# A change to a kernel

A Trainium2 kernel in raw Bass. Each change is traced through the code before it is run; then its result is given, and at the end why.

## The inputs

From the reference program:

~~~python
D_MODEL = 1024
BATCH = 1
SEQ = 256
DEPTH = 2
GRID_W = 64
CTX_LEN = 256
D_FF = 2816
CONV_WIDTH = 31
CONV_PAD = (CONV_WIDTH - 1) // 2
N_Q_HEADS = 16
N_KV_HEADS = 4
HEAD_DIM = 64
WINDOW = 128
BLOCK = 128
ROPE_BASE = 10000.0
NORM_EPS = 1e-6
N_MOD = 9
N_CONV_LAYERS = (DEPTH + 1) // 2
N_ATTN_LAYERS = DEPTH // 2
Q_DIM = N_Q_HEADS * HEAD_DIM
KV_DIM = N_KV_HEADS * HEAD_DIM
N_HEADS = D_MODEL // HEAD_DIM
MOBA_HEADS = N_HEADS // 2
DIL_HEADS = N_HEADS - MOBA_HEADS
MOBA_BLOCK = 256
MOBA_TOPK = 3
MOBA_QCHUNK = 16
DIL_PAIRS = ((128, 1), (512, 4), (2048, 16))
DIL_BLOCK = 128
NSA_HEADS = N_HEADS
NSA_GROUPS = 4
NSA_HPG = NSA_HEADS // NSA_GROUPS
NSA_CMP_LEN = 32
NSA_CMP_STRIDE = 16
NSA_CMP_HIDDEN = 2 * HEAD_DIM
NSA_SEL_BLOCK = 64
NSA_SEL_TOPN = 16
NSA_WINDOW = 512
NSA_WIN_BLOCK = 128
NSA_QCHUNK = 32
NSA_FORCE = 1.0e6
REL_BUCKETS = 32
REL_MAX_DIST = 2048
FFN_HIDDEN = -((-8 * D_MODEL) // (3 * 256)) * 256
PLE_DIM = 256
N_EVEN = (DEPTH + 1) // 2
def setup_inputs(seed=0):
    out = dict(first_inputs(seed))
    for name, value in second_inputs(seed + 1).items():
        if name != "x":
            out[name + "_2"] = value
    return out
def setup_inputs(seed=0):
    import zlib
    import numpy as np
    out = dict(_drawn_inputs(seed))
    spreads = {}
    factors = {'conv_pw1_b': 8.0,
     'conv_dw_b': 5.316,
     'conv_ln_b': 7.179,
     'conv_pw2_b': 4.038,
     'attn_sink': 8.0,
     'norm_mix_2': 8.0,
     'norm_ffn_2': 5.176,
     'norm_ple_2': 200.0,
     'qn_moba_2': 8.0,
     'kn_moba_2': 8.0,
     'qn_dil_2': 8.0,
     'kn_dil_2': 8.0,
     'qn_nsa_2': 8.0,
     'kn_cmp_2': 100.314,
     'kn_slc_2': 8.0,
     'kn_win_2': 8.0,
     'cmp_k_pos_2': 8.0,
     'cmp_k_b1_2': 64.0,
     'cmp_k_b2_2': 187.564,
     'cmp_v_pos_2': 24.371,
     'cmp_v_b1_2': 200.0,
     'cmp_v_b2_2': 64.0}
    for name, (base, spread) in spreads.items():
        noise = np.random.default_rng([zlib.crc32(name.encode()), seed]).standard_normal(out[name].shape)
        drawn = base * np.exp(spread * noise) if base else spread * noise
        out[name] = jnp.asarray(drawn.astype(out[name].dtype))
    for name, factor in factors.items():
        out[name] = (out[name] * factor).astype(out[name].dtype)
    return out
~~~

## The kernel

This version passes the check below. Parts that the changes do not touch are left out, as marked.

~~~python
from contextlib import ExitStack
import numpy as np
import concourse.bass as bass
from concourse import mybir
F32 = mybir.dt.float32
F32R = mybir.dt.float32r
ALU = mybir.AluOpType
ACT = mybir.ActivationFunctionType
AX = mybir.AxisListType
P = 128
D = 1024
DT = D // P
S = 256
HID = 2816
HT = HID // P
NH, HD, NKV = 16, 64, 4
SLAB_K, SLAB_N = 8, 256
SLAB = SLAB_K * SLAB_N
# ... lines 19 to 37 left out
def line_tables():
    m = np.arange(384)
    d = 255 - m
    hot = (rel_bucket(d)[None, :] == np.arange(32)[:, None]) & (d >= 0)[None, :]
# ... lines 42 to 50 left out
def rope_tables():
# ... lines 52 to 57 left out
    scale = HD ** -0.5
# ... lines 59 to 86 left out
VCOL = {}
_at = 0
for _name, _n in VECTORS:
    VCOL[_name] = _at
    _at += _n
NVEC = _at
NCONST = 4 * P + 2 * NCMP + 4
class Stage:
    def __init__(self, kind, slabs=0, T=S, mod=None, layer=0, ada=0, gate=None, how=None, gain=None, what=None):
        self.kind, self.slabs, self.T, self.mod, self.layer = kind, slabs, T, mod, layer
        self.ada, self.gate, self.how, self.gain, self.what = ada, gate, how, gain, what
def ffn_stages(layer, tokens, ada=0, mod=None):
    return [Stage("up", 22 + ada, T=tokens, ada=ada), Stage("down", 12, T=tokens, mod=mod)]
def make_plan():
    st = [Stage("start"), Stage("ada", 10)]
    both = 2 * S
# ... lines 103 to 137 left out
def plan_with_counts():
    at = dict(up=0, rs=0, add=0, n=0, m=0, u=0, h=0, sq=0, sum=0, std=0, g=0, q=0, att=0, qk=0)
    plan = make_plan()
    made, before = 0, None
    for st in plan:
        st.made = made
        st.add0, st.up0, st.rs0 = at["add"], at["up"], at["rs"]
        st.n0, st.m0, st.g0, st.q0, st.qk0, st.att0 = at["n"], at["m"], at["g"], at["q"], at["qk"], at["att"]
        st.u0, st.h0, st.sq0, st.sum0, st.std0 = at["u"], at["h"], at["sq"], at["sum"], at["std"]
# ... lines 147 to 154 left out
        elif st.kind == "norm":
# ... lines 156 to 159 left out
            at["rs"] += 1
            at["h"] += st.items if st.how != "final" else 0
            made = st.items
        elif st.kind == "conv":
            at["u"] += DT
            at["h"] += DT
            made = DT
        elif st.kind == "att":
            at["att"] += 1
        elif st.kind == "qknorm":
# ... lines 170 to 188 stand in the diff
    return 2 + m // 2
class Steps:
    def __init__(self, eng, sem):
        self.eng, self.sem, self.n, self.dyn = eng, sem, 0, 0
    def done(self, ins):
        ins.then_inc(self.sem, 1)
        self.n += 1
        self.eng.wait_ge(self.sem, self.n + self.dyn)
# ... lines 197 to 205 left out
def across(ap, n, at=1):
    dims = [list(x) for x in ap.ap]
    dims.insert(at, [0, n])
    return bass.AP(ap.tensor, ap.offset, dims)
def build(nc, slabs_d, x_d, vec_d, const_d, w2_d, tab_d, hot_d, rope_d, mask_d, p_d, out_d, stop_after=None):
    plan, NS = plan_with_counts()
    if stop_after is not None:
        end = plan[stop_after]
# ... lines 214 to 219 stand in the diff
        def sb(name, shape, dt=F32, where=ctx):
            return where.enter_context(nc.sbuf_tensor(name, shape, dt))
        def sem(name):
            return ctx.enter_context(nc.semaphore(name))
# ... lines 224 to 226 left out
        raw = sb("raw", [P, 2, SLAB])
        whi = sb("whi", [P, 2, SLAB], F32R)
        wlo = sb("wlo", [P, 2, SLAB], F32R)
        const = sb("const", [P, NCONST])
        vec = sb("vec", [P, NVEC])
        w2 = sb("w2", [P, 256])
        gate_sb = sb("gate_sb", [P, 2, 512])
        prod = sb("prod", [P, 2, 512])
        rs = sb("rs", [P, 2 * S])
# ... lines 236 to 241 left out
        eps = sb("eps", [P, 1])
        tab = sb("tab", [33, NH])
        gb = sb("gb", [P, DT, 2])
        junk = sb("junk", [P, 1])
        junk_act = sb("junk_act", [P, 1])
        spare = sb("spare", [P, 32])
        with ExitStack() as ffn:
            ghi = sb("ghi", [P, HT, 2 * S], F32R, ffn)
            glo = sb("glo", [P, HT, 2 * S], F32R, ffn)
# ... lines 251 to 256 stand in the diff
            diag_hi = sb("diag_hi", [P, 2 * BLOCK, len(PE_TILES), P], F32R, cv)
            diag_lo = sb("diag_lo", [P, 2 * BLOCK, len(PE_TILES), P], F32R, cv)
            uhi = sb("uhi", [P, 2 * len(PE_TILES), SP_], F32R, cv)
            ulo = sb("ulo", [P, 2 * len(PE_TILES), SP_], F32R, cv)
# ... lines 261 to 298 left out
        ones = const[:, 2 * P:3 * P]
# ... lines 300 to 302 left out
        sq = gate_sb
        ub2 = ubuf[:, :, :, :].rearrange("p a s t -> p (a s) t")
        ub = prod[:, :, :].rearrange("p a (b c) -> p (a b) c", c=S)
        acc = ctx.enter_context(nc.psum_tensor("acc", [P, 2, 2, 512], F32))
        Mod = ctx.enter_context(nc.psum_tensor("Mod", [P, 512], F32))
# ... lines 308 to 313 stand in the diff
        lo_ready = sem("lo_ready")
        half_used = sem("half_used")
        slab_used = sem("slab_used")
        acc_free = [sem("acc_free0"), sem("acc_free1")]
        loaded = sem("loaded")
        vec_landed = sem("vec_landed")
        const_landed = sem("const_landed")
        x_landed = sem("x_landed")
# ... lines 322 to 324 left out
        row_ready = sem("row_ready")
        row_turned = sem("row_turned")
# ... lines 327 to 329 left out
        sq_ready = sem("sq_ready")
        sq_added = sem("sq_added")
        sum_done = sem("sum_done")
        std_ready = sem("std_ready")
        rs_ready = sem("rs_ready")
# ... lines 335 to 340 left out
        dve_step = sem("dve_step")
        act_step = sem("act_step")
        lines_ready = sem("lines_ready")
# ... lines 344 to 373 left out
        blk_hi = sem("blk_hi")
        blk_lo = sem("blk_lo")
        vm_landed = sem("vm_landed")
        vm_zero = sem("vm_zero")
# ... lines 378 to 383 stand in the diff
            m = st.m0
            if m:
                eng.wait_ge(acc_free[0], 1 + (m + 1) // 2)
                eng.wait_ge(acc_free[1], 1 + m // 2)
            if st.u0:
                eng.wait_ge(u_ready, st.u0)
# ... lines 390 to 395 stand in the diff
            e = j - PE_TILES[0]
            return acc[:, e // 2, e % 2, :]
        def scaled_row(engine, st, k):
            c, s = place(st, k)
            cols = slice(S * s, S * s + S)
            if st.how == "mod":
                g = mA[:, st.mod, c, s:s + 1]
            elif st.how == "gain":
                g = vec[:, st.gain + c:st.gain + c + 1]
            else:
                g = vec[:, VCOL["final_g"] + c:VCOL["final_g"] + c + 1]
            dst = x[:, c, cols] if st.how == "final" else ub[:, k % 4, :]
            return engine.scalar_tensor_tensor(dst, x[:, c, cols], g, rs[:, cols], ALU.mult, ALU.mult)
        @block.sync
# ... lines 410 to 419 stand in the diff
                sp.dma_start(raw[:, (NS - 1) % 2, :], slabs_d[NS - 1]).then_inc(slab_landed[(NS - 1) % 2], 16)
            x_final(sp, plan[-1])
            sp.dma_start(out_d, x[:, :, 0:S]).then_inc(stored, 16)
            sp.wait_ge(stored, 16)
        @block.gpsimd
        def _(pool):
            nc.gpsimd.memset(eps[:, :], EPS).then_inc(eps_ready, 1)
            nc.gpsimd.memset(tab[:, :], 1.0).then_inc(eps_ready, 1)
# ... lines 428 to 437 left out
            pool.sem_inc(sq_added, 1)
            pool.wait_ge(eps_ready, 3)
            pool.dma_start(tab[0:32, :], tab_d).then_inc(loaded, 16)
            pool.dma_start(hot[:, :], hot_d).then_inc(loaded, 16)
            pool.wait_ge(lines_ready, 2)
            pool.dma_start(lines_d, lines[:, :]).then_inc(lines_done, 16)
# ... lines 444 to 447 left out
            def norm_share(st):
                x_final(pool, st)
                pool.wait_ge(rs_ready, st.rs0 + 1)
                for k in range(1, st.items, 2):
                    if k >= 4:
                        pool.wait_ge(h_ready, st.h0 + k - 3)
                    nc.gpsimd.tensor_tensor(ub[:, k % 4, :], x[:, k, 0:S], rs[:, 0:S], ALU.mult).then_inc(u_pool, 1)
            go, skewed = 0, False
            for st in plan:
                if st.kind == "norm" and st.shared:
                    norm_share(st)
                if st.kind == "down" and not skewed:
                    skewed = True
                    pool.wait_ge(slab_used, st.n0)
                    pool.dma_start(skew_d, bass.AP(lines_d.tensor, 0, [[0, P], [1, NH * 768]])).then_inc(skew_done, 16)
# ... lines 463 to 494 left out
        def _(act):
            step = Steps(act, act_step)
            act.dma_start(vec[:, :], vec_d).then_inc(vec_landed, 16)
            act.dma_start(const[:, :], const_d).then_inc(const_landed, 16)
            act.dma_start(w2[:, :], w2_d).then_inc(const_landed, 16)
# ... lines 500 to 510 stand in the diff
                nc.scalar.activation(spare[:, at:at + 1], eps[:, :], func)
            def start(st):
                act.wait_ge(vec_landed, 16)
                act.wait_ge(eps_ready, 3)
                step.done(nc.scalar.activation(cs[:, :, 0], vec[:, VCOL["c"]:VCOL["c"] + DT], ACT.Silu))
                step.done(nc.scalar.activation(cs[:, :, 1], vec[:, VCOL["c_ctx"]:VCOL["c_ctx"] + DT], ACT.Silu))
# ... lines 517 to 537 stand in the diff
                for first, count, per in ((0, both, 4), (both, 11 - both, 2)):
                    if not count:
                        continue
                    n = st.n0 + 4 * first
                    m = st.m0 + 2 * first
                    with act.Fori(0, count) as i:
                        nc.scalar.activation(junk_act[:, :], eps[:, :], ACT.Silu)
                        if per == 4:
                            ada_row(n, st.q0, i, per)
                            hi(n + 2, i, per)
# ... lines 548 to 559 left out
                        nc.scalar.activation(ghi[:, bass.ds(2 * first + 2 * i, 2), 0:st.T], prod[:, :, 0:st.T],
                                             ACT.Copy).then_inc(g_hi, 1)
            def residual(st):
                ks = st.slabs // 4
                with act.Fori(0, 2) as i:
                    for c in range(2):
                        for kk in range(ks):
                            if kk == ks - 1:
                                m = st.m0 + c
                                act.wait_ge(acc_free[m % 2], freed(m) + i)
                                act.wait_ge(sq_added, st.add0 + c + 1 + 2 * i)
                                nc.scalar.activation(sq[:, :, 0:st.T], x[:, bass.ds(2 * c + 4 * i, 2), 0:st.T],
                                                     ACT.Square).then_inc(sq_ready, 1)
# ... lines 573 to 587 stand in the diff
                    if not st.shared:
                        act.wait_ge(u_ready, st.u0 + k + 1)
                    elif k % 2:
                        act.wait_ge(u_pool, st.up0 + k // 2 + 1)
# ... lines 592 to 595 left out
                    if st.how == "mod":
                        ins = nc.scalar.activation(dst, ub[:, k % 4, :], ACT.Identity,
                                                   bias=mB[:, st.mod, c, s:s + 1])
                    elif k % 2:
                        ins = nc.scalar.activation(dst, ub[:, k % 4, :], ACT.Copy,
                                                   scale=vec[:, st.gain + c:st.gain + c + 1])
# ... lines 602 to 604 left out
            def first_tap(j):
                w, b = VCOL["dw_w"] + CONV_W * j, VCOL["dw_b"] + j
                nc.scalar.activation(v[:, j, :].rearrange("p (s t) -> p s t", s=2), ub2[:, 2 * j:2 * j + 2, 0:S],
                                     ACT.Identity, bias=vec[:, b:b + 1], scale=vec[:, w:w + 1]).then_inc(tap0_ready, 1)
            def u_high(j):
                e = 2 * (j - PE_TILES[0])
                nc.scalar.activation(uhi[:, e:e + 2, :], ub2[:, 2 * j:2 * j + 2, :], ACT.Copy).then_inc(u_split, 1)
            def gated(st, i):
                act.wait_ge(acc_free[(st.m0 + 1) % 2], freed(st.m0 + 1) + i)
            def diagonals(b):
# ... lines 615 to 617 left out
                for t in range(BLOCK * b, min(BLOCK * b + BLOCK, CONV_W)):
                    for e in range(len(PE_TILES)):
                        at = CONV_W * e + t
                        nc.scalar.activation(diag_hi[:, t % (2 * BLOCK), e, :], ident, ACT.Copy,
                                             scale=tap_hi[:, at:at + 1].bitcast(F32))
                        ins = nc.scalar.activation(diag_lo[:, t % (2 * BLOCK), e, :], ident, ACT.Copy,
                                                   scale=tap_lo[:, at:at + 1])
                ins.then_inc(diag_ready, 1)
            def pw1(st):
# ... lines 627 to 629 left out
                for i in range(4):
# ... lines 631 to 639 left out
                    for t in range(2):
                        at = VCOL["pw1_b"] + DT + t + 2 * i
                        ins = nc.scalar.activation(gate_sb[:, t, :], acc[:, st.m0 % 2, t, :], ACT.Sigmoid,
                                                   bias=vec[:, at:at + 1])
# ... lines 644 to 648 left out
            def conv(st):
# ... lines 650 to 655 left out
                for j in PE_TILES:
                    ins = nc.scalar.activation(v[:, j, :], conv_out(j), ACT.Identity,
                                               bias=vec[:, VCOL["dw_b"] + j:VCOL["dw_b"] + j + 1])
                    if j != PE_TILES[0]:
                        ins.then_inc(acc_free[(j - PE_TILES[0]) // 2], 1)
                for c in range(DT):
                    act.wait_ge(d_ready, c + 1)
                    if c >= 2:
                        act.wait_ge(sum_done, st.sum0 + c - 1)
                    nc.scalar.activation(sq[:, c % 2, :], v[:, c, :], ACT.Square).then_inc(sq_ready, 1)
                preload(ACT.Sqrt)
                act.wait_ge(sum_done, st.sum0 + 8)
                nc.scalar.activation(rs[:, :], sums[:, :], ACT.Sqrt, bias=eps[:, 0:1], scale=1.0 / D)\
                    .then_inc(std_ready, 1)
                preload(ACT.Silu)
                for c in range(DT):
# ... lines 672 to 674 left out
                    step.done(nc.scalar.activation(sq[:, c % 2, :], v[:, c, :], ACT.Silu,
                                                   bias=vec[:, VCOL["ln_b"] + c:VCOL["ln_b"] + c + 1]))
                    nc.scalar.activation(hhi[:, c, :], sq[:, c % 2, :], ACT.Copy).then_inc(h_hi, 1)
# ... lines 678 to 690 left out
            def qknorm(st):
                n, m = st.n0, st.m0
                with act.Fori(0, st.slabs // 2) as i:
# ... lines 694 to 699 left out
                    for c in range(2):
                        act.wait_ge(sum_done, st.sum0 + c + 1 + 2 * i)
                        act.wait_ge(qk_done, st.qk0 + c + 1 + 2 * i)
                        nc.scalar.activation(prod[:, c, :], B[1 + c][:, :], ACT.Sqrt, bias=eps[:, 0:1],
                                             scale=1.0 / HD).then_inc(std_ready, 1)
            def vab(st):
                with act.Fori(0, 2) as i:
                    for c in range(2):
                        m = st.m0 + c
                        act.wait_ge(slab_used, st.n0 + c + 1 + 2 * i)
                        nc.scalar.activation(
                            vt[:, :].rearrange("p (a b) -> p a b", a=2)[:, :, bass.ds(512 * i + 256 * c, S)],
                            acc[:, m % 2, :, 0:S], ACT.Copy).then_inc(acc_free[m % 2], 1)
# ... lines 713 to 732 left out
            def cmp_(st):
                for kv in range(2):
                    act.wait_ge(cmp_dve, kv + 1)
                    nc.scalar.activation(bhi[:, kv], blk[:, kv], ACT.Copy).then_inc(blk_hi, 1)
# ... lines 737 to 745 left out
                step.done(nc.scalar.activation(kf, B[1][:, 0:64], ACT.Identity,
                                               bias=vec[:, VCOL["cmp_k_b2"]:VCOL["cmp_k_b2"] + 1]))
                nc.scalar.activation(kcsq[:, :], kf, ACT.Square).then_inc(cmp_act, 1)
# ... lines 749 to 754 left out
                for g in range(NKV):
                    act.wait_ge(cmp_pe, 8 + g)
                    nc.scalar.activation(PcT[:, g, :, :], B[1 + g % 2][:, 0:256], ACT.Copy).then_inc(cmp_act, 1)
# ... lines 758 to 771 left out
            def att(st):
# ... lines 773 to 775 left out
                def exps(u):
                    act.wait_ge(m_ready, A0 + u + 1)
                    sp = stt4[:, u % 4]
                    keys = 512 if st.what == "window" else P * (u % 2 + 1)
                    for s in range(2 if st.what == "nsa" else 1):
                        ins = nc.scalar.activation(sc[:, u % 4, keys * s:keys * (s + 1)],
                                                   sc[:, u % 4, keys * s:keys * (s + 1)], ACT.Exp,
                                                   bias=sp[:, 2 + s:3 + s], accum_out=sp[:, 4 + s:5 + s])
# ... lines 784 to 793 left out
                def out_hi(pair):
                    act.wait_ge(pv_done, 2 + A0 + 4 * pair + 4)
                    nc.scalar.activation(ohi[:, pair, :], acc[:, pair % 2, 0, 0:S], ACT.Copy).then_inc(o_hi, 1)
# ... lines 797 to 825 left out
            for st in plan:
                if st.kind in run:
                    run[st.kind](st)
        @block.vector
        def _(dve):
            step = Steps(dve, dve_step)
            def lo(n, i=0, per=0, halves=(0, 1)):
                if n >= NS:
                    return
# ... lines 835 to 864 stand in the diff
                    M = Mod[:, 144 * st.layer + 2 * tile:144 * st.layer + 2 * tile + 2 * DT]
                    b = VCOL["ada_b"] + 72 * st.layer + tile
                    step.done(nc.vector.tensor_tensor(dst, M.rearrange("p (a b) -> p a b", b=2),
                                                      across(vec[:, b:b + DT], 2, 2), ALU.add))
                if gate is not True:
                    g = VCOL["norm_g"] + DT * (3 * st.layer + st.mod)
                    sums_of(mB[:, st.mod], first)
                    sums_of(mA[:, st.mod], first + DT)
                    step.done(nc.vector.scalar_tensor_tensor(mA[:, st.mod], mA[:, st.mod], 1.0,
                                                             across(vec[:, g:g + DT], 2, 2), ALU.add, ALU.mult))
                if gate is not False:
                    sums_of(mG[:, st.mod], first + 2 * DT)
                    if st.mod != 1:
# ... lines 878 to 886 stand in the diff
                def low(k):
                    c, s = place(st, k)
                    cols = slice(S * s, S * s + S)
                    dve.wait_ge(h_hi, st.h0 + k + 1)
                    if st.how == "mod":
                        ins = nc.vector.scalar_tensor_tensor(hlo[:, c, cols], ub[:, k % 4, :],
                                                             mB[:, st.mod, c, s:s + 1],
                                                             hhi[:, c, cols].bitcast(F32), ALU.add, ALU.subtract)
# ... lines 895 to 914 left out
            def up(st):
                both = st.ada // 2
                for first, count, per in ((0, both, 4), (both, 11 - both, 2)):
# ... lines 918 to 922 left out
                    with dve.Fori(0, count) as i:
# ... lines 924 to 928 left out
                        dve.wait_ge(g_lo, st.g0 + first + 1 + i)
                        nc.vector.tensor_tensor(prod[:, :, 0:T], gate_sb[:, :, 0:T], acc[:, (m + 1) % 2, :, 0:T],
                                                ALU.mult).then_inc(acc_free[(m + 1) % 2], 1)
                        lo(n + per + 1, i, per, (1,))
                        dve.wait_ge(g_hi, st.g0 + first + 1 + i)
# ... lines 934 to 936 left out
            def residual(st):
# ... lines 938 to 950 left out
                with dve.Fori(0, 2) as i:
                    for c in range(2):
                        m = st.m0 + c
                        for kk in range(ks):
                            n = st.n0 + ks * c + kk
                            if kk == ks - 1:
# ... lines 957 to 970 left out
                                dve.wait_ge(sq_ready, st.sq0 + c + 1 + 2 * i)
                                dve.wait_ge(sq_added, st.add0 + c + 1 + 2 * i)
                                nc.vector.tensor_tensor(prod[:, :, 0:st.T], prod[:, :, 0:st.T], sq[:, :, 0:st.T],
                                                        ALU.add).then_inc(sq_added, 1)
                            lo(n + 2, i, 2 * ks)
            def chain(first, last):
                for i in range(first, last):
# ... lines 978 to 987 left out
                    nc.vector.scalar_tensor_tensor(tile, ub2[:, 2 * j:2 * j + 2, t:t + S], vec[:, w:w + 1], tile,
                                                   ALU.mult, ALU.add).then_inc(conv_dve, 1)
# ... lines 990 to 1020 left out
            def conv(st):
# ... lines 1022 to 1026 left out
                for c in range(DT):
                    nc.vector.tensor_tensor(v[:, c, :], v[:, c, :], rs[:, :], ALU.subtract).then_inc(d_ready, 1)
                dve.wait_ge(std_ready, st.std0 + 1)
# ... lines 1030 to 1080 left out
            def cmp_(st):
# ... lines 1082 to 1117 left out
                for q, ncol in ((0, 7), (1, NCMP)):
# ... lines 1119 to 1125 left out
                    nc.vector.tensor_tensor(pc, pc, across(cst[:, 2, :], ncol, 2), ALU.mult).then_inc(cmp_dve, 1)
            def att(st):
                A0 = 32 * st.att0
                win, nsa = st.what == "window", st.what == "nsa"
                nc.vector.memset(junk[:, :], 0.0).then_inc(att_ready, 1)
# ... lines 1131 to 1144 left out
                def biased(u):
                    q, b = u % 2, u % 4
                    sp = stt4[:, b]
# ... lines 1148 to 1150 left out
                    bias = mask[:, q, :] if win else bt[:, u // 2, P * (1 - q):S]
# ... lines 1152 to 1165 left out
                def normalised(u):
                    q, b = u % 2, u % 4
                    sp = stt4[:, b]
# ... lines 1169 to 1198 left out
            def plegate(st):
                for c in range(4):
# ... lines 1201 to 1206 left out
                    nc.vector.tensor_tensor(xx, xx, t, ALU.add).then_inc(acc_free[m % 2], 1)
# ... lines 1208 to 1215 left out
        def _(pe):
# ... lines 1217 to 1224 left out
            def second_half(n, i=0, per=0):
                pe.wait_ge(lo_ready, n + 1 + i * per)
# ... lines 1227 to 1241 left out
            def tokens_of(n, m, count, cols=SLAB_N, i=0, per=0):
                for tt in range(count):
                    o = acc[:, m % 2, tt, 0:cols] if count == 2 else \
                        acc[:, m % 2, tt // 2, SLAB_N * (tt % 2):SLAB_N * (tt % 2) + SLAB_N]
                    for k in range(SLAB_K):
# ... lines 1247 to 1253 left out
                        nc.tensor.matmul(o, hhi[:, k, ks], whi[:, n % 2, a:a + cols], start=(k == 0), stop=False)
                        nc.tensor.matmul(o, hlo[:, k, ks], whi[:, n % 2, a:a + cols], start=False, stop=False)
                        ins = nc.tensor.matmul(o, hhi[:, k, ks], wlo[:, n % 2, a:a + cols], start=False,
                                               stop=(k == SLAB_K - 1))
                return ins
# ... lines 1259 to 1265 stand in the diff
            def ada_slab(n, q, i, per):
                slab_there(n, i, per)
                for k in range(SLAB_K):
                    if k == SLAB_K // 2:
                        ins.then_inc(half_used, 1)
                        second_half(n, i, per)
                    cols = slice(k * SLAB_N, (k + 1) * SLAB_N)
                    for half, w in enumerate((whi, wlo)):
                        ins = nc.tensor.matmul(B[2 + q % 2][0:4, 0:SLAB_N], c4[:, k, :], w[:, n % 2, cols],
                                               start=(k + half == 0), stop=(k + half == SLAB_K))
                ins.then_inc(slab_used, 1)
            def ada_turn(q, i):
                pe.wait_ge(row_ready, q + 2 + 2 * i)
                pair = Mod[:, bass.ds(4 * q + 8 * i, 8)].rearrange("p (a t s) -> p a t s", a=2, t=2)
# ... lines 1280 to 1302 stand in the diff
                tiles_of(n, m, (hhi, hlo), st.T, i, per, paced=st if c == 0 else None).then_inc(slab_used, 1)
            def up(st):
                both = st.ada // 2
                for first, count, per in ((0, both, 4), (both, 11 - both, 2)):
                    if not count:
                        continue
                    n, m = st.n0 + 4 * first, st.m0 + 2 * first
                    with pe.Fori(0, count) as i:
# ... lines 1311 to 1322 left out
            def residual(st):
# ... lines 1324 to 1332 left out
                with pe.Fori(0, 2) as i:
                    for c in range(2):
                        m = st.m0 + c
                        set_free(m, i, 2)
                        for kk in range(ks):
# ... lines 1338 to 1340 left out
                            tiles_of(n, m, op, st.T, i, 2 * ks, SLAB_K * kk, nk, kk == 0, kk == ks - 1,
                                     paced=st if st.kind == "pw2" and c == 0 else None).then_inc(slab_used, 1)
            def conv(st):
# ... lines 1344 to 1366 left out
                for c in range(DT):
                    pe.wait_ge(sq_ready, st.sq0 + c + 1)
                    nc.tensor.matmul(sums[:, :], ones, sq[:, c % 2, :], start=(c == 0), stop=(c == DT - 1))\
                        .then_inc(sum_done, 1)
            def qkv(st):
# ... lines 1372 to 1380 left out
                for j in range(5):
# ... lines 1382 to 1385 left out
                    nc.tensor.matmul(B[1 + j % 2][:, :], rot, t, start=True, stop=True).then_inc(rot_done, 1)
            def qknorm(st):
                n, m = st.n0, st.m0
                with pe.Fori(0, st.slabs // 2) as i:
# ... lines 1390 to 1393 left out
                    for c in range(2):
                        pe.wait_ge(acc_free[(m + c) % 2], freed(m + c) + i)
                        nc.tensor.matmul(B[1 + c][:, :], headones, sq[:, c, :], start=True, stop=True)\
                            .then_inc(sum_done, 1)
# ... lines 1398 to 1410 left out
            def cmp_(st):
# ... lines 1412 to 1433 left out
                nc.tensor.matmul(B[2][:, 0:64], headones, kcsq[:, :], start=True, stop=True).then_inc(cmp_pe, 1)
                pe.wait_ge(cmp_dve, 4)
                pe.wait_ge(qk_done, 2 + st.qk0)
                for q, ncol in ((0, 7), (1, NCMP)):
                    for par in range(2):
                        bank = B[(1, 2, 3, 0)[2 * q + par]]
                        rows = slice(64 * par, 64 * par + 64)
# ... lines 1441 to 1453 left out
            def att(st):
# ... lines 1455 to 1464 left out
                def scores(u):
                    q, tile, g = u % 2, u // 4, u // 8
                    rows = slice(HD * (u // 2 % 2), HD * (u // 2 % 2) + HD)
# ... lines 1468 to 1487 left out
                def values(u):
                    q, pair, g = u % 2, u // 4, u // 8
                    rows = slice(HD * (u // 2 % 2), HD * (u // 2 % 2) + HD)
# ... lines 1491 to 1494 left out
                    first = True
                    if nsa:
                        nc.tensor.matmul(o, Vm[:, u // 2, :], PcT[:, g, q, :], start=True, stop=False)
                        first = False
                    nk = 4 if win else q + 1
                    ns = 2 if nsa else 1
                    for s in range(ns):
                        for k in range(nk):
# ... lines 1503 to 1507 left out
                            first = False
# ... lines 1509 to 1551 left out
def stream(z):
    out = []
    ada = slabs_of(np.asarray(z["ada_w"][0])) + slabs_of(np.asarray(z["ada_w"][1]))
# ... lines 1555 to 1557 left out
    def ffn(wi, wo, extra=0):
# ... lines 1559 to 1573 left out
    for layer in range(2):
        if layer == 0:
            qa, ka, va, qb, kb, vb = np.split(z["w_in_ab_2"][0], 6, axis=1)
            out.extend(slabs_of(np.concatenate([qa, qb, ka, kb, va, vb], 1)))
            wo = z["w_out_ab_2"][0]
        else:
# ... lines 1580 to 1583 left out
            wo = z["w_out_nsa_2"][0]
# ... lines 1585 to 1595 left out
def vectors(z):
# ... lines 1597 to 1601 left out
    parts = dict(
# ... lines 1603 to 1608 left out
        qk_gain_ab=np.concatenate([h(g) for g in gains_ab], 1),
        qk_gain_nsa=np.concatenate([h(g) for g in gains_nsa], 1),
# ... lines 1611 to 1614 left out
def arrays_of(z):
# ... lines 1616 to 1619 left out
    out = dict(
        slabs=stream(z), x_in=tok.reshape(2 * S, DT, P).transpose(2, 1, 0), vec=vectors(z),
# ... lines 1622 to 1634 left out
~~~

## The check

Each version is built for the chip and then run in the instruction-level simulator with its race detector on. The run must end, and the outputs must be finite and agree with the reference within bounds. A version can fail by a data race, a semaphore race, a deadlock, NaN or inf, wrong values, a read of memory that it has not written, or a refusal by the build. The simulator fills memory that was never written with NaN and refuses most reads of bytes that still belong to an earlier tile. The race detector takes semaphore waits and drains, with what follows from them, as order. Queue order serves between TensorE's matmuls and transposes, except in the row-tile case below; on another engine it does not order a compute instruction's write after an earlier compute instruction's read, whatever the distance. It also counts as data races, when nothing orders them, two engines on one PSUM bank and 32-partition quadrant, reads included; two matmuls from different row tiles of one tiling mode into one bank and quadrant; and two Pool instructions in which different Q7 cores both read or both write the same 16 partitions, the cores being counted from each operand's start partition. A wait on an engine's compute instruction covers its earlier compute instructions. Most reads of SBUF or PSUM bytes last written under another tensor's name are refused, padding included.

## Change 1, to the kernel above

~~~diff
--- before.py
+++ after.py
@@ -170,19 +170,20 @@
             at["qk"] += st.slabs
             at["sum"] += st.slabs
             at["std"] += st.slabs
-        if st.kind in ("down", "pw2", "wo"):
+        if st.kind in ("down", "pw2", "wo", "ada"):
             at["sq"] += 4
             at["add"] += 4
         if st.kind in ("norm", "conv"):
-            st.summed = st.kind == "norm" and before in ("down", "pw2", "wo")
+            st.summed = st.kind == "norm" and before in ("down", "pw2", "wo", "ada")
             at["sq"] += 0 if st.summed else DT
             at["sum"] += 1 if st.summed else DT
             at["std"] += 1
         if st.kind not in ("mods", "pleload"):
             before = st.kind
     return plan, at["n"]
+EXTRA = 8
 def landed(n):
-    return 16 * (n // 2 + 1)
+    return 16 * (n // 2 + 1) if n < 2 else 16 * ((n - EXTRA) // 2 + 1)
 def room(m):
     return 1 + m // 2
 def freed(m):
@@ -214,6 +215,7 @@
         end.kind = "end"
         plan = plan[:stop_after] + [end]
         NS = plan[-2].n0 + plan[-2].slabs + 2
+    opening = plan[3]
     lines_d = nc.dram_tensor("lines_dram", (NH, 768), F32, kind="Internal").ap()
     skew_d = nc.dram_tensor("skew_dram", (P, 2 * NH * 384), F32, kind="Internal").ap()
     with ExitStack() as ctx:
@@ -251,6 +253,7 @@
         with ExitStack() as first:
             hot = sb("hot", [33, 768], F32, first)
             lines = sb("line_rows", [NH, 768], F32, first)
+            ada_raw = sb("ada_raw", [P, EXTRA, SLAB], F32, first)
         with ExitStack() as cv:
             ubuf = sb("ubuf", [P, DT, 2, SP_], F32, cv)
             v = sb("v", [P, DT, 2 * S], F32, cv)
@@ -308,6 +311,7 @@
         B = [Mod] + [ctx.enter_context(nc.psum_tensor(f"bank{i}", [P, 512], F32)) for i in (5, 6, 7)]
         sums = B[1]
         slab_landed = [sem("slab_landed0"), sem("slab_landed1")]
+        ada_landed = [sem(f"ada_landed{j}") for j in range(EXTRA)]
         hi_half = sem("hi_half")
         hi_ready = sem("hi_ready")
         lo_half = sem("lo_half")
@@ -378,6 +382,7 @@
         p_landed = sem("p_landed")
         p_split = sem("p_split")
         pool_go = sem("pool_go")
+        mods_read = sem("mods_read")
         stored = sem("stored")
         block = ctx.enter_context(nc.Block())
         def x_final(eng, st):
@@ -390,6 +395,8 @@
                 eng.wait_ge(u_pool, st.up0)
             else:
                 eng.wait_ge(x_landed, 16)
+        def raw_of(n, cols):
+            return ada_raw[:, n - 2, cols] if 2 <= n < 2 + EXTRA else raw[:, n % 2, cols]
         def place(st, k):
             return (k // 2, k % 2) if st.items == 2 * DT else (k, 0)
         def conv_out(j):
@@ -410,10 +417,19 @@
         def _(sp):
             sp.dma_start(raw[:, 0, :], slabs_d[0]).then_inc(slab_landed[0], 16)
             sp.dma_start(raw[:, 1, :], slabs_d[1]).then_inc(slab_landed[1], 16)
-            with sp.Fori(0, (NS - 2) // 2) as i:
+            for j in range(2):
+                sp.dma_start(ada_raw[:, j, :], slabs_d[2 + j]).then_inc(ada_landed[j], 16)
+            sp.dma_start(x[:, :, :], x_d).then_inc(x_landed, 16)
+            for j in range(2, EXTRA):
+                sp.dma_start(ada_raw[:, j, :], slabs_d[2 + j]).then_inc(ada_landed[j], 16)
+            sp.wait_ge(lo_ready, 1)
+            sp.dma_start(raw[:, 0, :], slabs_d[10]).then_inc(slab_landed[0], 16)
+            sp.wait_ge(lo_ready, 2)
+            sp.dma_start(raw[:, 1, :], slabs_d[11]).then_inc(slab_landed[1], 16)
+            with sp.Fori(0, (NS - 12) // 2) as i:
                 for c in range(2):
-                    sp.wait_ge(lo_ready, 2 * i + (c + 1))
-                    sp.dma_start(raw[:, c, :], slabs_d[bass.ds(2 * i + (c + 2), 1)].rearrange("a p n -> p (a n)"))\
+                    sp.wait_ge(lo_ready, 2 * i + (c + 11))
+                    sp.dma_start(raw[:, c, :], slabs_d[bass.ds(2 * i + (c + 12), 1)].rearrange("a p n -> p (a n)"))\
                       .then_inc(slab_landed[c], 16)
             if NS % 2:
                 sp.wait_ge(lo_ready, NS - 2)
@@ -500,11 +516,14 @@
             def hi(n, i=0, per=0):
                 if n >= NS:
                     return
-                act.wait_ge(slab_landed[n % 2], landed(n) + i * (8 * per))
+                if 2 <= n < 2 + EXTRA:
+                    act.wait_ge(ada_landed[n - 2], 16)
+                else:
+                    act.wait_ge(slab_landed[n % 2], landed(n) + i * (8 * per))
                 for cols, used, ready in ((FIRST, half_used, hi_half), (SECOND, slab_used, hi_ready)):
                     if n >= 2:
                         act.wait_ge(used, n - 1 + i * per)
-                    nc.scalar.activation(whi[:, n % 2, cols], raw[:, n % 2, cols], ACT.Copy).then_inc(ready, 1)
+                    nc.scalar.activation(whi[:, n % 2, cols], raw_of(n, cols), ACT.Copy).then_inc(ready, 1)
             spares = iter(range(32))
             def preload(func):
                 at = next(spares)
@@ -517,21 +536,34 @@
                 nc.scalar.activation(c4[:, :, 0:2], cs[:, :, :], ACT.Copy).then_inc(c_ready, 1)
                 hi(0)
                 hi(1)
-                act.dma_start(x[:, :, :], x_d).then_inc(x_landed, 16)
             def ada_row(n, q, i, per):
                 act.wait_ge(slab_used, n + 1 + i * per)
                 if q >= 2:
                     act.wait_ge(row_turned, q // 2 + i)
                 at = 32 * (q % 2)
                 nc.scalar.activation(arow[at:at + 4, :], B[2 + q % 2][0:4, 0:SLAB_N], ACT.Copy).then_inc(row_ready, 1)
+            def squares(st, first, last):
+                for c in range(first, last):
+                    if c >= 2:
+                        act.wait_ge(sum_done, st.sum0 + c - 1)
+                    nc.scalar.activation(sq[:, c % 2, 0:st.T], x[:, c, 0:st.T], ACT.Square).then_inc(sq_ready, 1)
+            def root(st):
+                act.wait_ge(sum_done, st.sum0 + (1 if st.summed else DT))
+                nc.scalar.activation(rs[:, 0:st.T], sums[:, 0:st.T], ACT.Sqrt, bias=eps[:, 0:1], scale=1.0 / D)\
+                    .then_inc(std_ready, 1)
             def ada(st):
-                for c in range(2):
-                    ada_row(st.n0 + c, st.q0 + c, 0, 0)
-                    hi(st.n0 + c + 2)
-                with act.Fori(0, st.slabs // 2 - 1) as i:
+                for p in range(st.slabs // 2):
                     for c in range(2):
-                        ada_row(st.n0 + c + 2, st.q0 + c + 2, i, 2)
-                        hi(st.n0 + c + 4, i, 2)
+                        hi(st.n0 + 2 * p + c + 2)
+                        ada_row(st.n0 + 2 * p + c, st.q0 + 2 * p + c, 0, 0)
+                        if p == 4 and c == 0:
+                            root(opening)
+                    if p in (1, 2):
+                        act.wait_ge(x_landed, 16)
+                        for g in (2 * p - 2, 2 * p - 1):
+                            act.wait_ge(sq_added, st.add0 + g + 1)
+                            nc.scalar.activation(sq[:, :, :], x[:, 2 * g:2 * g + 2, :], ACT.Square)\
+                                .then_inc(sq_ready, 1)
             def up(st):
                 both = st.ada // 2
                 act.wait_ge(lines_done, 16)
@@ -573,15 +605,10 @@
                             hi(st.n0 + 2 + ks * c + kk, i, 2 * ks)
             def norm(st):
                 x_final(act, st)
-                T = st.T
-                if not st.summed:
-                    for c in range(DT):
-                        if c >= 2:
-                            act.wait_ge(sum_done, st.sum0 + c - 1)
-                        nc.scalar.activation(sq[:, c % 2, 0:T], x[:, c, 0:T], ACT.Square).then_inc(sq_ready, 1)
-                act.wait_ge(sum_done, st.sum0 + (1 if st.summed else DT))
-                nc.scalar.activation(rs[:, 0:T], sums[:, 0:T], ACT.Sqrt, bias=eps[:, 0:1], scale=1.0 / D)\
-                    .then_inc(std_ready, 1)
+                if st is not opening:
+                    if not st.summed:
+                        squares(st, 0, DT)
+                    root(st)
                 if st.how == "final":
                     return
                 for k in range(st.items):
@@ -835,30 +862,45 @@
                 for half in halves:
                     cols, ready, low = ((FIRST, hi_half, lo_half), (SECOND, hi_ready, lo_ready))[half]
                     dve.wait_ge(ready, n + 1 + i * per)
-                    nc.vector.tensor_tensor(wlo[:, n % 2, cols], raw[:, n % 2, cols],
+                    nc.vector.tensor_tensor(wlo[:, n % 2, cols], raw_of(n, cols),
                                             whi[:, n % 2, cols].bitcast(F32), ALU.subtract).then_inc(low, 1)
             def let_pool_load():
                 nc.vector.memset(junk[:, :], 0.0).then_inc(pool_go, 1)
             def start(st):
-                dve.wait_ge(vec_landed, 16)
-                dve.wait_ge(const_landed, 32)
-                for col in (VCOL["qk_gain_ab"], VCOL["qk_gain_nsa"]):
-                    nc.vector.tensor_scalar(vec[:, col:col + 4], vec[:, col:col + 4], HD ** -0.5, None, ALU.mult)
+                lo(0)
                 dve.wait_ge(c_ready, 1)
                 nc.vector.tensor_tensor(c4[:, :, 2:4], cs[:, :, :], c4[:, :, 0:2].bitcast(F32), ALU.subtract)\
                     .then_inc(c_ready, 1)
+                lo(1)
+                step.done(nc.vector.memset(prod[:, :, :], 0.0))
                 for j in range(2):
                     dve.wait_ge(line_pe, j + 1)
-                    nc.vector.tensor_copy(lines[:, 384 * j:384 * j + 384], B[1 + j][0:NH, 0:384])\
+                    nc.vector.tensor_copy(lines[:, 384 * j:384 * j + 384], acc[0:NH, 0, j, 0:384])\
                         .then_inc(lines_ready, 1)
-                lo(0)
-                lo(1)
+                dve.wait_ge(vec_landed, 16)
+                for col in (VCOL["qk_gain_ab"], VCOL["qk_gain_nsa"]):
+                    nc.vector.tensor_scalar(vec[:, col:col + 4], vec[:, col:col + 4], HD ** -0.5, None, ALU.mult)
+            def inverse(st):
+                dve.wait_ge(std_ready, st.std0 + 1)
+                nc.vector.reciprocal(rs[:, 0:st.T], rs[:, 0:st.T]).then_inc(rs_ready, 1)
             def ada(st):
-                with dve.Fori(0, st.slabs // 2) as i:
-                    lo(st.n0 + 2, i, 2)
-                    lo(st.n0 + 3, i, 2)
-            def mods(st):
-                dve.wait_ge(row_turned, st.q0 // 2)
+                for n in range(2, 12):
+                    lo(n)
+                    if n in (5, 7):
+                        for g in (n - 5, n - 4):
+                            dve.wait_ge(sq_ready, st.sq0 + g + 1)
+                            dve.wait_ge(sq_added, st.add0 + g + 1)
+                            nc.vector.tensor_tensor(prod[:, :, :], prod[:, :, :], sq[:, :, :], ALU.add)\
+                                .then_inc(sq_added, 1)
+                    if n == 9:
+                        mods(plan[2], st.q0 + 8)
+                        nc.vector.memset(junk[:, :], 0.0).then_inc(mods_read, 1)
+                    if n == 10:
+                        inverse(opening)
+            def mods(st, rows=None):
+                if st is plan[2] and rows is None:
+                    return
+                dve.wait_ge(row_turned, (rows or st.q0) // 2)
                 gate = st.gate
                 first = 24 * st.mod
                 def sums_of(dst, tile):
@@ -878,9 +920,8 @@
                         step.done(nc.vector.tensor_scalar(mG[:, st.mod], mG[:, st.mod], 0.5, None, ALU.mult))
             def norm(st):
                 x_final(dve, st)
-                T = st.T
-                dve.wait_ge(std_ready, st.std0 + 1)
-                nc.vector.reciprocal(rs[:, 0:T], rs[:, 0:T]).then_inc(rs_ready, 1)
+                if st is not opening:
+                    inverse(st)
                 dve.wait_ge(rs_ready, st.rs0 + 1)
                 def scaled(k):
                     scaled_row(nc.vector, st, k).then_inc(u_ready, 1)
@@ -1259,7 +1300,7 @@
             def start(st):
                 pe.wait_ge(loaded, 32)
                 for j in range(2):
-                    nc.tensor.matmul(B[1 + j][0:NH, 0:384], tab[:, :], hot[:, 384 * j:384 * j + 384],
+                    nc.tensor.matmul(acc[0:NH, 0, j, 0:384], tab[:, :], hot[:, 384 * j:384 * j + 384],
                                      start=True, stop=True).then_inc(line_pe, 1)
                 pe.wait_ge(c_ready, 2)
                 pe.wait_ge(const_landed, 32)
@@ -1280,23 +1321,33 @@
                 for t in range(2):
                     ins = nc.tensor.matmul(pair[:, :, t, :], arow[:, P * t:P * t + P], pick, start=True, stop=True)
                 ins.then_inc(row_turned, 1)
+            def square_sums(st, first, last):
+                for c in range(first, last):
+                    pe.wait_ge(sq_ready, st.sq0 + c + 1)
+                    nc.tensor.matmul(sums[:, 0:st.T], ones, sq[:, c % 2, 0:st.T], start=(c == 0), stop=(c == DT - 1))\
+                        .then_inc(sum_done, 1)
+            def added_sums(st):
+                pe.wait_ge(sq_added, st.add0 + 1)
+                for c in range(2):
+                    ins = nc.tensor.matmul(sums[:, 0:st.T], ones, prod[:, c, 0:st.T], start=(c == 0), stop=(c == 1))
+                ins.then_inc(sum_done, 1)
             def ada(st):
-                with pe.Fori(0, st.slabs // 2) as i:
+                for p in range(st.slabs // 2):
                     for c in range(2):
-                        ada_slab(st.n0 + c, st.q0 + c, i, 2)
-                    ada_turn(st.q0, i)
+                        ada_slab(st.n0 + 2 * p + c, st.q0 + 2 * p + c, 0, 0)
+                    if p == 4:
+                        pe.wait_ge(mods_read, 1)
+                    ada_turn(st.q0 + 2 * p, 0)
+                    if p == 3:
+                        added_sums(opening)
+                pe.wait_ge(lines_ready, 2)
             def norm(st):
-                T = st.T
+                if st is opening:
+                    return
                 if st.summed:
-                    pe.wait_ge(sq_added, st.add0 + 1)
-                    for c in range(2):
-                        ins = nc.tensor.matmul(sums[:, 0:T], ones, prod[:, c, 0:T], start=(c == 0), stop=(c == 1))
-                    ins.then_inc(sum_done, 1)
-                    return
-                for c in range(DT):
-                    pe.wait_ge(sq_ready, st.sq0 + c + 1)
-                    nc.tensor.matmul(sums[:, 0:T], ones, sq[:, c % 2, 0:T], start=(c == 0), stop=(c == DT - 1))\
-                        .then_inc(sum_done, 1)
+                    added_sums(st)
+                else:
+                    square_sums(st, 0, DT)
             def half_pair(st, c, n, m, i, per):
                 slab_there(n, i, per)
                 set_free(m, i, 2)
~~~

### Trace

1. The hunks, in order.
- Counts: "ada" joins the kinds that add 4 to `sq` and `add`, and the kinds after which a norm is `summed`. `EXTRA = 8`, new `landed`.
- `opening = plan[3]`.
- `ada_raw` [P, 8, 2048] F32 in the `first` stack; semaphores `ada_landed[0..7]` and `mods_read`; helper `raw_of`.
- SP: slabs 2..9 go to `ada_raw`, `x` moves here from ACT, slabs 10 and 11 are issued by hand, and the loop starts at slab 12.
- ACT: `hi` waits and source; `ada` unrolled, with squares and `root(opening)` inside; `norm` skips these for `opening`.
- DVE: `lo` source, `start` reordered, a memset of `prod`, adds, `mods(plan[2])` and `inverse(opening)` inside `ada`.
- PE: line matmuls move from B[1], B[2] to `acc[0:NH, 0, j]`; `ada` unrolled with `added_sums(opening)`.

2. Counts. `ada` is stage 1, so n0, q0, sq0, add0 and sum0 are 0 there. `mods` does not change `before`, so a norm at `plan[3]` has `before == "ada"` and `summed` true, with add0 = 4, sum0 = 0, std0 = 0. `make_plan` is left out past its first lines; `mods(plan[2], ...)`, the `opening` name and `both = 2 * S` fit ada, mods, norm. `sq_added` starts at 1 from `pool.sem_inc(sq_added, 1)`; four adds make 5, which is `st.add0 + 1`. Later stages shift by the same 4.

3. Slab waits. `landed(0) = landed(1) = 16`. `landed(10) = 16 * (2 // 2 + 1) = 32`: slab 0, then slab 10, on `slab_landed[0]`. `landed(12) = 48`, the first loop trip. Slabs 2..9 each wait for 16 on their own semaphore, so no two DMAs in flight share one. The Trainium skill states that only the full 16 means all data has landed.

4. Reuse of `raw`. Slab 10 waits `lo_ready >= 1`, which follows `lo(0)`, itself after `hi_ready >= 1`. Slab 12 waits `2*0 + 0 + 11 = 11`, the end of `lo(10)`. Trip i loads 12+2i+c after `lo(10+2i+c)`. For even NS the last loop slab is NS-1; for odd NS the tail loads NS-1 after `lo_ready >= NS - 2`, the end of `lo(NS-3)`. The counts close.

5. Space and aliasing. `first` grows to 3072 + 3072 + 65536 = 71680 bytes; `ffn` holds 2 × 22 × 512 × 4 = 180224 / 2 = 90112 bytes for both tensors: each is 22 × 2048 = 45056, so 90112 in total. The stacks are siblings, so the peak does not rise on account of `first`.
Can `ghi` or `glo` overwrite `ada_raw` under a reader? The last readers are `hi(9)` and `lo(9)`. PE slab 9 needs both through `slab_there` and `second_half` (`lo_ready` 10), and then increments `slab_used` to 10. ACT waits on that in `ada_row(9)`. DVE waits `hi_ready` 12 in `lo(11)`, and `hi(11)` waited `slab_used >= 10`. Both writers are therefore ordered by semaphores, not by queue position.
Could an early memset elsewhere in those bytes be lost? The part of the Pool stream is left out, but the larger `ghi`/`glo` region is overwritten soon afterwards in either version, so nothing there could have survived before.

6. Start, DVE. `lo(0)` waits for `hi(0)`, which comes after ACT's `c_ready` increment and needs only slab 0. Then `c_ready` goes to 2 for PE. No cycle. The removed `const_landed` wait: the remaining `start` work on DVE reads only `vec`, after `vec_landed`. PE still waits `const_landed, 32` before its ada work, and every later DVE wait on PE carries this. The gain scaling moves after the line copies; its vec columns are separate from those of `mods`.

7. Lines in `acc`. The two matmuls write banks (0,0) and (0,1); DVE copies bank j after `line_pe >= j + 1`, so while bank 0 is read PE can write only bank 1 of `acc`. The next PE writer of `acc` is `up`. Is it held? `pe.wait_ge(lines_ready, 2)` ends PE's `ada`. `acc_free` alone would not cover it, but this line does.

8. ACT/PE ladder. p=0: `hi(2)` waits `slab_used >= 1`, `ada_row(0)` the same; `hi(3)` and `ada_row(1)` wait 2. PE after slab 1 blocks in `ada_turn(0)` on `row_ready >= 2`, which ACT reaches without PE's work on slab 2. p=2: `hi(6)` waits 5, `ada_row(4)` waits `slab_used` 5 and `row_turned` 2. p=4: `hi(10)` waits 9, `hi(11)` waits 10, `ada_row(9)` gives `row_ready` 10 for `ada_turn(8)`. B[2] and B[3] are rewritten only after the turn that waited for their rows; `arow` only after `row_turned >= p`.

9. Squares. ACT after p=1 does g=0,1 and after p=2 does g=2,3; DVE adds 0,1 after `lo(5)` and 2,3 after `lo(7)`. `hi(5)` precedes ACT's g=0, and `hi(7)` its g=2, so neither engine waits on work queued behind its own wait. ACT's g=1 rewrites `sq` only after `sq_added >= 2`, the first DVE read. DVE's chain on `prod` waits its own preceding increment, and the g=0 read follows `step.done(memset)`. `x` is read after `x_landed`. The initial 1 can come only from Pool, since DVE's first increment is itself behind `sq_added >= 1`.

10. Sum and root. PE after the p=3 turn waits `sq_added >= 5`, then reads `prod` into B[1], `sum_done` 1. ACT's `root` follows `ada_row(8)`, reads B[1] and sets `std_ready` 1; DVE `inverse` is after `lo(10)`, whose `hi(10)` precedes `root`. PE writes only B[2], B[3] and Mod meanwhile. `ub` aliases `prod`: the first DVE write in `norm` follows `std_ready`, hence the PE read. `gate_sb` writes by ACT in `up` follow `sum_done`, hence DVE's last read.

11. `mods` early. After `lo(9)` DVE waits `row_turned >= 4`. Turn p writes Mod columns 8p..8p+7, so columns 0..31 exist. With `gate` False, mB reads 0..15 and mA 16..31, which is covered. Were the gate otherwise, columns 32..47 would be needed, which ten slabs (40 columns) could not supply even before; so False is forced by the passing code.
Does the fifth turn collide with DVE's reads in the Mod bank? PE waits `mods_read >= 1`, incremented after all `step.done` waits. PE's slab 9 needs `lo(9)`, queued before `mods`, so DVE is not waiting on PE beyond turn 3. The stage call returns early, and ACT sees mB through `u_ready`.

12. Norm. For `opening`, ACT and PE skip what was already done, and DVE waits `rs_ready >= 1` from `inverse`. `x_final` still waits `x_landed`. Operands are ordinary: fp32 matmuls into one bank of 512, SBUF vector inputs starting at partition 0.

13. No fault was found. The riskiest accesses are the fifth Mod turn beside DVE's reads, closed by `pe.wait_ge(mods_read, 1)`, and the `ada_raw` alias, closed by the `slab_used` 10 chain. The remaining doubt is in the left-out plan and Pool lines. The forecast is a pass.

Verdict before the run: it passes the check (chance of passing: 86 in 100).

### Result

The version passed the check. It also gave the right result on a Trainium2 chip.

## Why change 1 passed

A near version failed with a data race:

~~~text
PsumBankConflict: PSUM bank conflict (core 0): PE WRITE(Mod) and the earlier DVE READ(Mod) both use PSUM bank 4, partitions 0-31, and nothing orders them: the earlier instruction is DVE instruction #32 and engine PE is only synchronized with DVE instructions through #30.
Prior Instruction I-3221 : DVE TensorTensor wait:S[dve_step]>=2 out=[dt.float32@mA_set:[[48, 128], [1, 16]]] in=[dt.float32@Mod_set+16:[[512, 128], [1, 16]], dt.float32@vec_set+56:[[626, 128], [1, 8], [0, 2]]] op=AluOpType.add  update:S[dve_step]++1
[cut]
~~~

From that version to this one:

~~~diff
--- before.py
+++ after.py
@@ -383,4 +383,5 @@
         p_split = sem("p_split")
         pool_go = sem("pool_go")
+        mods_read = sem("mods_read")
         stored = sem("stored")
         block = ctx.enter_context(nc.Block())
@@ -894,4 +895,5 @@
                     if n == 9:
                         mods(plan[2], st.q0 + 8)
+                        nc.vector.memset(junk[:, :], 0.0).then_inc(mods_read, 1)
                     if n == 10:
                         inverse(opening)
@@ -1334,4 +1336,6 @@
                     for c in range(2):
                         ada_slab(st.n0 + 2 * p + c, st.q0 + 2 * p + c, 0, 0)
+                    if p == 4:
+                        pe.wait_ge(mods_read, 1)
                     ada_turn(st.q0 + 2 * p, 0)
                     if p == 3:
~~~

The tightest place is the Mod bank. After `lo(9)`, DVE runs `mods(plan[2], st.q0 + 8)`, whose `sums_of` adds read Mod columns 0 to 31, while PE still has the fifth `ada_turn` to write into the same PSUM bank. The columns are disjoint (the fifth turn writes 32 to 39), but the check counts two engines on one bank and 32-partition quadrant, and the PSUM page says the same: guard by bank × quadrant, not by address.

`pe.wait_ge(mods_read, 1)`, placed before the turn at `p == 4`, keeps it right. DVE increments `mods_read` from a memset issued after `mods`, in which each printed add is followed by the `step.done` wait, so the increment follows the completed reads.

The near version lacks exactly the semaphore, that memset and that wait. Its message names a DVE `TensorTensor` reading `Mod_set+16` into `mA_set` with `ALU.add`: the `sums_of(mA[:, st.mod], first + DT)` read. The other side is a PE write to Mod in bank 4, likely the fifth turn. PE was synchronized with DVE only through instruction #30, and the reader was #32. Slab 9 waits on `lo`, which is queued before `mods`, so it orders none of these reads.

The trace in hindsight. The forecast was right. Step 11 decided it: it found the fifth turn beside DVE's Mod reads and closed it with `mods_read`, the very line whose absence fails the near version. Its "columns 0..31" recounts: four turns of 8 columns each, and the message's offset 16 with 16 elements is the mA half.

Step 5 is muddled: "180224 / 2 = 90112 bytes for both tensors". 22 × 512 × 4 is 45056 bytes for each tensor, so 90112 for both is right, but 2 × 22 × 512 × 4 is already 90112, not 180224. The conclusion stands, since 71680 is smaller.

Step 6 is too wide where it says that the remaining `start` work on DVE "reads only `vec`": `lo(0)`, `lo(1)`, the `c4` subtraction and the line copies also read `raw`, `whi`, `cs`, `c4` and `acc`. None of them reads `const` or `w2`, so dropping the `const_landed` wait there is still sound.

Steps 2 and 11 leaned on left-out plan lines for `opening` and `gate`, and step 5 on left-out Pool lines; the pass settles these for the check.

To carry over. When a reader of a PSUM bank is moved ahead of later matmuls into that bank, check for a wait by PE on the reader's completion even where the columns are disjoint, because the hazard goes by bank and quadrant.
